# A change to a kernel

A Trainium2 kernel in raw Bass for eight cores. Each change is traced through the code before it is run; then its result is given, and at the end why.

## The inputs

From the reference program:

~~~python
D_MODEL = 1024
BATCH = 16
SEQ = 256
DEPTH = 2
DEC_BATCH = 2
DEC_SEQ = 4096
PAST_LEN = 512
GRID_W = 64
N_ADA = 6
D_FF = 4 * D_MODEL
EPS = 1e-6
NEG_INF = -1e30
Q_BLOCK = 128
ROPE_THETA = 10000.0
POOL_WIDTH = D_MODEL // 2
POOL_WINDOWS = (2, 4, 8, 16)
N_POOL_GROUPS = len(POOL_WINDOWS)
POOL_GROUP = POOL_WIDTH // N_POOL_GROUPS
MLA_HEADS = 8
MLA_NOPE = 64
MLA_ROPE = 32
MLA_QK = MLA_NOPE + MLA_ROPE
MLA_V = 64
Q_LORA = 256
KV_LORA = 128
SPLIT0 = (POOL_WIDTH, POOL_WIDTH + Q_LORA, POOL_WIDTH + Q_LORA + KV_LORA)
IN0_WIDTH = POOL_WIDTH + Q_LORA + KV_LORA + MLA_ROPE
OUT0_WIDTH = POOL_WIDTH + MLA_HEADS * MLA_V
NA_HEADS = 16
NA_HEAD_DIM = D_MODEL // NA_HEADS
NA_KH = 8
NA_KW = 16
def setup_inputs(seed: int = 0) -> dict:
    key = jax.random.key(seed)
    keys = jax.random.split(key, 48)
    counter = [0]
    def nk():
        counter[0] += 1
        return keys[counter[0] - 1]
    def nrm(shape, s=1.0):
        return s * jax.random.normal(nk(), shape, jnp.float32)
    def dense(shape, fan_in, s=1.0):
        return nrm(shape, s * fan_in ** -0.5)
    def gain(shape):
        return 1.0 + nrm(shape, 0.05)
    return {
        "x_prompt": nrm((BATCH, SEQ, D_MODEL)),
        "x_sample": nrm((DEC_BATCH, DEC_SEQ, D_MODEL)),
        "cache_l0_mla_ckv": nrm((DEC_BATCH, PAST_LEN, KV_LORA)),
        "cache_l0_mla_krope": nrm((DEC_BATCH, PAST_LEN, MLA_ROPE)),
        "cache_l1_na_k": nrm((DEC_BATCH, PAST_LEN, NA_HEADS, NA_HEAD_DIM)),
        "cache_l1_na_v": nrm((DEC_BATCH, PAST_LEN, NA_HEADS, NA_HEAD_DIM)),
        "c": nrm((DEC_BATCH, D_MODEL)),
        "c_ctx": nrm((D_MODEL,)),
        "w_ada_l0": dense((D_MODEL, N_ADA * D_MODEL), D_MODEL, 0.5),
        "b_ada_l0": nrm((N_ADA * D_MODEL,), 0.02),
        "norm_mix_l0": gain((D_MODEL,)),
        "norm_mlp_l0": gain((D_MODEL,)),
        "w_mlp1_l0": dense((D_MODEL, D_FF), D_MODEL),
        "w_mlp2_l0": dense((D_FF, D_MODEL), D_FF),
        "w_in_l0": dense((D_MODEL, IN0_WIDTH), D_MODEL),
        "q_lora_norm_l0": gain((Q_LORA,)),
        "kv_lora_norm_l0": gain((KV_LORA,)),
        "w_q_up_l0": dense((Q_LORA, MLA_HEADS * MLA_QK), Q_LORA),
        "w_kv_up_l0": dense((KV_LORA, MLA_HEADS * (MLA_NOPE + MLA_V)), KV_LORA),
        "mla_q_norm_l0": gain((MLA_QK,)),
        "mla_k_norm_l0": gain((MLA_QK,)),
        "w_pool_l0": dense((N_POOL_GROUPS, POOL_GROUP, POOL_GROUP), POOL_GROUP),
        "pool_scale_l0": gain((POOL_WIDTH,)),
        "w_out_l0": dense((OUT0_WIDTH, D_MODEL), OUT0_WIDTH),
        "w_ada_l1": dense((D_MODEL, N_ADA * D_MODEL), D_MODEL, 0.5),
        "b_ada_l1": nrm((N_ADA * D_MODEL,), 0.02),
        "norm_mix_l1": gain((D_MODEL,)),
        "norm_mlp_l1": gain((D_MODEL,)),
        "w_mlp1_l1": dense((D_MODEL, D_FF), D_MODEL),
        "w_mlp2_l1": dense((D_FF, D_MODEL), D_FF),
        "w_in_l1": dense((D_MODEL, 3 * D_MODEL), D_MODEL),
        "na_q_norm_l1": gain((NA_HEAD_DIM,)),
        "na_k_norm_l1": gain((NA_HEAD_DIM,)),
        "rel_bias_l1": nrm((NA_HEADS, 2 * NA_KH - 1, 2 * NA_KW - 1), 0.2),
        "w_out_l1": dense((D_MODEL, D_MODEL), D_MODEL),
    }
~~~

## The kernel

This version passes the check below. Parts that the changes do not touch are left out, as marked.

~~~python
import numpy as np
from contextlib import ExitStack
import concourse.bass as bass
import concourse.mybir as mybir
from concourse.bass_utils import run_bass_kernel_spmd
F32 = mybir.dt.float32
BF16 = mybir.dt.bfloat16
AF = mybir.ActivationFunctionType
ALU = mybir.AluOpType
AXX = mybir.AxisListType.X
D = 1024
EPS = 1e-6
# ... lines 13 to 23 left out
        self.sem, self.marks, self.known, self.step = sem, marks, known, step
# ... lines 25 to 29 left out
    def at(self, *key):
        return self.marks[key] if self.known else self.step
# ... lines 32 to 45 left out
def na_chunks():
    out = []
    for m in range(12):
        ra, rb = na_rows(2 * m), na_rows(2 * m + 1)
        out.append((m, min(ra[0], rb[0]) if rb else ra[0], max(ra[1], rb[1]) if rb else ra[1]))
# ... lines 51 to 55 left out
A_ADD, G_ADD = (0, 1, 3, 4, 6, 7), (2, 5)
N_ORDER, N_SLOT = (2, 0, 1, 3, 4, 5, 6, 7), (0, 1, 2, 0, 1, 2, 0, 1)
def a_add(name):
    if name[0] == "c":
        return tuple(range(8))
    return N_ORDER if name == "p" else A_ADD
# ... lines 62 to 69 left out
def pool_parts(b):
# ... lines 71 to 73 left out
    for wt in range(4 * (b - 1) - 1, min(4 * b, 11) + 1):
        out.append((16 if wt < 0 else 4 + wt, {2: 3, 9: 4}.get(wt, 0), (wt - 4 * (b - 1)) * 128))
    return out
def band_cut(g, b, kind, first):
    half = WINS[g] // 2
    lo, hi = first - (half - 1), first + 128 + half
    if b == 0:
        s = first // 256 * 256
# ... lines 82 to 87 left out
def tasks(g):
    h, u = unit(g)
    out = []
    j, r = divmod(u, 6)
    if h == 0 and j < 8:
        kb = KBO[j + 2]
        if r == 0:
            out.append(("K", 0, kb))
        elif r < 5:
            out.append(("V", kb * 4 + r - 1))
        elif j % 2 == 1:
            out.append(("Q", 1, j // 2))
    if h and h < 7 and u in (10, 22, 34, 46):
        out.append(("Q", h + 1, (u - 10) // 12))
    if h % 2 == 1 and h < 7 and r == 2 and 1 <= j <= 8:
        out.append(("K", h // 2 + 1, KBO[j - 1]))
# ... lines 104 to 113 stand in the diff
def ada_piece(n):
    n += 4
    return n // 12, n % 12
PRO = [("Q", 0, 1), ("K", 0, 0), ("Q", 0, 2), ("K", 0, 1), ("Q", 0, 3)] + [("V", t) for t in range(8)] + [("Q", 0, 0)]
PRO_BANK = (7, 0, 6, 1, 2)
PREP = list(PRO)
for g_ in range(8 * UNITS):
    PREP += [t for t in tasks(g_) if t[0] != "A" or t[2] == 0]
PREP_AT = {(k[:2] if k[0] in "AT" else k): i for i, k in enumerate(PREP)}
def prep_bank(key):
    i = PREP_AT[key]
    return PRO_BANK[i % 5] if i < len(PRO) else 7
def prep_before(key):
    i = PREP_AT[key]
    if i < len(PRO):
        return PREP[i - 5] if i >= 5 else None
# ... lines 130 to 132 left out
def emit(book, known):
    nc = bass.Bass("TRN2", target_bir_lowering=False)
    def din(name, shape):
        return nc.dram_tensor(name, list(shape), F32, kind="ExternalInput").ap()
    def dout(name, shape):
        return nc.dram_tensor(name, list(shape), F32, kind="ExternalOutput").ap()
# ... lines 139 to 177 left out
    with ExitStack() as st:
        psum = st.enter_context(nc.psum_tensor("psum", [128, 4096], F32))
# ... lines 180 to 272 left out
        ntmp[0].append(put("tmp_m3", 512))
        top[0] = X0
        KTL.append([put("KTL%d" % (2 + i), NTOK, BF16) for i in range(2)])
        QTL.append([put("QTL%d" % (2 + i), 1536, BF16) for i in range(2)])
        PL, E32 = [put("PL%d" % i, 1024, BF16) for i in range(4)], [put("E%d" % i, 1024) for i in range(2)]
        T1 = [put("T%d" % i, 1024) for i in range(2)]
# ... lines 279 to 281 left out
        ag_f.append([put("act1_%d" % i, 4 * 1536, BF16) for i in range(2)])
        mtmp.append([put("relu1_%d" % i, 512) for i in range(2)])
        assert top[0] <= R0
        top[0] = R4
        mh_f.append(put("h_mlp1", 8 * 1536, BF16))
        nsq.append(put("sq_m1", 4096, BF16))
        ntmp.append([put("tmp_m1%d" % i, 512) for i in range(3)])
        nrs.append([put("rs_m1%d" % i, 512) for i in range(2)])
# ... lines 290 to 314 left out
        xr_in, out_mm, out_ev = [sig("xr_in%d" % i, 16) for i in range(4)], sig("out_mm"), sig("out_ev")
        m1, relu, asq, m2, m2_ev = sig("m1"), sig("relu"), sig("asq"), sig("m2"), sig("m2_ev")
# ... lines 317 to 322 left out
        ev1, d_ln, d_rc, nr1, l_o, l_oe = sig("ev1"), sig("d_ln"), sig("d_rc"), sig("nr1"), sig("l_o"), sig("l_oe")
        y_st = sig("y_st", 16)
        segs = {0: [(tb * 512, NB[tb], cond_of(tb)) for tb in range(4)], 1: [(0, 512, 0), (512, 512, 1), (1024, 512, 1)]}
        def mlp_bufs(layer):
            ns = len(segs[layer])
# ... lines 328 to 330 left out
            return ns, hv, ag
# ... lines 332 to 335 left out
        for layer in range(2):
# ... lines 337 to 339 left out
            ns, hv, _ = mlp_bufs(layer)
            for si, (c0, n, cd) in enumerate(segs[layer]):
                NORMS["m%d.%d" % (layer, si)] = (XT[layer][:, :, c0:c0 + n], hv[:, :, si * 512:si * 512 + n], n, layer, 4, 3, cd, nsq[layer], ntmp[layer], nrs[layer],
# ... lines 343 to 371 left out
        def z_use(key, bank):
            ZUSE.append((key, bank))
        for i, name in enumerate(BLK):
            if name in KB_OF:
                EUSE.append(("k", i))
                RS2.append(("k", i))
            if i < 4:
                EUSE.append(("q", i))
                RS2.append(("q", i))
# ... lines 381 to 390 left out
            if kstat_at(i) is not None:
                STAT += [("k", kstat_at(i), a) for a in range(4)]
                EUSE.append(("r", kstat_at(i)))
                for a in range(4):
                    z_use(("k", kstat_at(i), a), 4 + a % 2)
            if 1 <= i <= 4:
                for t in range(4 * i - 4, 4 * i):
                    for half in range(2):
                        z_use(("qs", t, half), 6 - t % 2 * 2 + half)
                    STAT.append(("q", t))
            if i in (6, 7):
                EUSE.append(("tr", "q" if i == 6 else 0))
        EUSE.append(("r", 9))
# ... lines 404 to 414 left out
        W_ORDER = [w % g for g in range(8) for w in ("m1.0.%d", "m2.0.%d")]
        W_ORDER += ["qk.0", "v.0", "qk.1", "v.1", "qk.2", "v.2", "qk.3", "v.3", "wo.0", "wo.1"]
        W_ORDER += [w % g for g in range(8) for w in ("m1.1.%d", "m2.1.%d")]
# ... lines 418 to 481 left out
        def tasks1(g):
            c, s = divmod(g, 22)
            out = []
            if c and s < 3:
                out.append((("st", "ln", "ev")[s], c) + KQ1[6])
# ... lines 487 to 489 left out
            if r == 0:
                if j >= 2:
                    out.append(("ev", c + 1) + KQ1[j - 2])
                if j:
                    out.append(("sq", c + 1) + KQ1[j - 1])
                if c < 6 and 1 <= j <= 4:
                    out.append(("ve", c // 2 + 1, (c % 2) * 4 + j - 1))
            if r == 1 and j:
                out.append(("st", c + 1) + KQ1[j - 1])
            if r < 2 and j < 7:
                out.append(("kq", c + 1) + KQ1[j] + (r,))
            if r == 2:
                if j:
                    out.append(("ln", c + 1) + KQ1[j - 1])
                if c < 6 and j < 4:
                    out.append(("va", c // 2 + 1, (c % 2) * 4 + j))
# ... lines 506 to 508 left out
        for g_ in range(176):
            for t_ in tasks1(g_):
                if t_[0] == "st":
                    B7.append(t_)
                elif t_[0] == "va":
                    B7.append(("v",) + t_[1:])
# ... lines 515 to 572 left out
        def tensor(eng):
            def mm(out, lhsT, rhs, start, stop):
                return eng.matmul(out, lhsT=lhsT, rhs=rhs, start=start, stop=stop)
            def norm(name):
                n, sqb, bank = NORMS[name][2], NORMS[name][7], NORMS[name][10]
                sqv = sqb[:, 0:8 * n].rearrange("p (c t) -> p c t", c=8)
                i = N_AT[name]
                if i and NORMS[N_LIST[i - 1]][10] == bank:
                    eng.wait_ge(n_ln.sem, n_ln.at(N_LIST[i - 1]))
                for c in range(8):
                    if c in A_SQ:
                        eng.wait_ge(n_sqa.sem, n_sqa.at(name, c))
                    else:
                        eng.wait_ge(n_sqg.sem, n_sqg.at(name, c))
                    t = mm(PB[bank][:, 0:n], ones_b, sqv[:, c, :], c == 0, c == 7)
                t.then_inc(n_ss.sem, n_ss.up(name))
# ... lines 589 to 703 left out
            def pool(g):
# ... lines 705 to 714 left out
                for b in range(4):
# ... lines 716 to 718 left out
                    for n, (tile, kind, first) in enumerate(parts):
                        k0, k1, c0, c1 = band_cut(g, b, kind, first)
# ... lines 721 to 739 left out
            def ada_mms(m, lo, hi):
                layer, pc = m // 12, m % 12
                bank = PB[7] if m >= 4 else PB[4 + m % 2]
                if lo == 0:
                    eng.wait_ge(w_in[ada_slot(m)].sem, w_in[ada_slot(m)].at("ada", m))
                for kc in range(lo, hi):
                    t = mm(bank[0:2, :], csb[:, kc, :], ada_w[ada_slot(m)][:, kc, :], kc == 0, kc == 7)
                if hi == 8:
                    t.then_inc(ada_mm.sem, ada_mm.up(m))
# ... lines 749 to 754 left out
            def prep_free(key):
# ... lines 756 to 777 left out
                elif p[0] == "A":
                    eng.wait_ge(ada_row.sem, ada_row.at(p[1] + 4))
                elif p[0] == "T":
# ... lines 781 to 783 left out
            def prep(task):
                kind = task[0]
                if kind == "K":
                    _, p, kb = task
                    prep_free(task)
                    t = mm(PB[prep_bank(task)], wkvup[:, p * 128:(p + 1) * 128], ckvn[:, blk(kb)], True, True)
                    t.then_inc(pk_mm.sem, pk_mm.up(p, kb))
                elif kind == "V":
                    t_ = task[1]
                    prep_free(task)
                    t = mm(PB[prep_bank(task)], ckvn[:, t_ * 128:(t_ + 1) * 128], wkvup[:, 512:1024], True, True)
                    t.then_inc(pv_mm.sem, pv_mm.up(t_))
                elif kind == "Q":
                    _, h, tb = task
                    prep_free(task)
                    for kc in range(2):
                        t = mm(PB[prep_bank(task)][:, 0:NB[tb]], wqup[:, kc, h * 128:(h + 1) * 128], qln[:, kc, own(tb)], kc == 0, kc == 1)
                    t.then_inc(pq_mm.sem, pq_mm.up(h, tb))
                elif kind == "A":
# ... lines 803 to 809 stand in the diff
                    h = task[1]
                    g = h * UNITS + UNITS - 1
                    prep_free(task)
                    for s in range(2):
                        for c in range(2):
                            t = mm(PB[7][:, s * 256:(s + 1) * 256], v_ones(h, 16 + 2 * s + c), PT[g % 3][:, (2 * s + c) * 256:(2 * s + c + 1) * 256],
                                   c == 0, c == 1)
                    t.then_inc(pv.sem, pv.up(g))
            def scores(g):
                h, u = unit(g)
                p, hh = divmod(h, 2)
                j = u // 6
                if u % 6 == 0:
                    eng.wait_ge(pk_ev.sem, pk_ev.at(p, KBO[j]))
                    eng.wait_ge(pk_ro.sem, pk_ro.at(p, KBO[j]))
                if u == 0:
# ... lines 826 to 841 left out
                    b = q0 // 512 - 1
                    if h and t_ == 0:
                        eng.wait_ge(raw_ev.sem, raw_ev.at(h - 1, b + 1))
                    if h == 0 and b in (0, 2):
                        if t_ == 8:
                            eng.wait_ge(a_one.sem, a_one.at())
                        if t_ < 8:
                            eng.wait_ge(pv_eva.sem, pv_eva.at(t_))
                        else:
                            eng.wait_ge(pv_evd.sem, pv_evd.at(t_))
                    t = mm(PB[b][:, 0:n], v_ones(h, t_), PT[g % 3][:, col:col + n], t_ == 0, t_ == 39)
                t.then_inc(pv.sem, pv.up(g))
            def mlp(layer):
                ns, hv, ag = mlp_bufs(layer)
                def up(g):
                    w1n = "m1.%d.%d" % (layer, g)
# ... lines 858 to 869 stand in the diff
                            t.then_inc(m1.sem, m1.up(layer, i))
                def down(g):
                    w2n = "m2.%d.%d" % (layer, g)
                    w2 = wview(w2n, 4, 1024)
                    eng.wait_ge(w_sig(w2n).sem, w_sig(w2n).at(w2n))
                    for si in range(ns):
                        eng.wait_ge(asq.sem, asq.at(layer, (g * ns + si) * 4 + 3))
                        n = segs[layer][si][1]
                        for m in range(8):
                            i = (g * ns + si) * 8 + m
                            if i >= 4:
                                eng.wait_ge(m2_ev.sem, m2_ev.at(layer, i - 4))
                            for j in range(4):
                                t = mm(PB[4 + i % 4][:, 0:n], w2[:, j, m * 128:(m + 1) * 128], ag[g % 2][:, j, si * 512:si * 512 + n], j == 0, j == 3)
                            t.then_inc(m2.sem, m2.up(layer, i))
                        if layer == 0 and g == 7 and si:
                            norm("c%d" % (si - 1))
# ... lines 887 to 894 left out
            for m in range(4):
                if m >= 2:
                    eng.wait_ge(ada_row.sem, ada_row.at(m - 2))
                ada_mms(m, 0, 8)
# ... lines 899 to 901 left out
                if m == 0:
                    norm("p")
            for i, name in enumerate(BLK):
                if i and i + 1 < len(BLK):
                    norm(BLK[i + 1])
# ... lines 907 to 910 left out
                if i == 0:
                    norm("w0")
# ... lines 913 to 952 left out
                for task in tasks(g):
                    prep(task)
            eng.wait_ge(wo_in.sem, wo_in.at(1))
            for tb in range(4):
                if tb == 0:
                    eng.wait_ge(mx_ev.sem, mx_ev.at(3, 3))
                eng.wait_ge(nrm.sem, nrm.at(7, tb))
                for m in range(8):
                    i = tb * 8 + m
                    if i >= 4:
                        eng.wait_ge(out_ev.sem, out_ev.at((i - 4) // 8, (i - 4) % 8))
                    for k in range(8):
                        rhs = po[:, k, own(tb)] if k < 4 else attn[:, k - 4, own(tb)]
                        t = mm(PB[3 + i % 4][:, 0:NB[tb]], wout[k // 4][:, k % 4, m * 128:(m + 1) * 128], rhs, k == 0, k == 7)
                    t.then_inc(out_mm.sem, out_mm.up(tb, m))
                if tb == 0:
# ... lines 969 to 975 stand in the diff
                i = KQ_AT[key]
                w = wview("qk.%d" % (c // 2), 8, 512)
                cols, n, _ = kq_cols(kind, j)
                col = (c % 2) * 256 + (128 if kind == "k" else 0)
                if lo == 0:
                    if kq_before(i):
                        eng.wait_ge(l_ev.sem, l_ev.at(*kq_before(i)))
                    if (kind, j) == ("k", 0):
                        wn = "qk.%d" % (c // 2)
                        eng.wait_ge(w_sig(wn).sem, w_sig(wn).at(wn))
                for kc in range(lo, hi):
                    t = mm(kq_bank(*key)[:, 0:n], w[:, kc, col:col + 128], hT1[:, kc, cols], kc == 0, kc == 7)
                if hi == 8:
                    t.then_inc(l_p.sem, l_p.up(*key))
            def kq_ones(c, kind, j):
                key = (c, kind, j)
# ... lines 992 to 1081 left out
            for tb in range(4):
# ... lines 1083 to 1085 left out
                if tb == 0:
                    norm("c3")
# ... lines 1088 to 1109 left out
                        kq_mm(*task[1:4], 4 * task[4], 4 * task[4] + 4)
                    elif task[0] == "va":
                        v_mm(task[1], task[2], 0)
                        v_mm(task[1], task[2], 1)
            values1(175)
            for n in range(2):
                eng.wait_ge(w_sig("wo.%d" % n).sem, w_sig("wo.%d" % n).at("wo.%d" % n))
            for qi in range(3):
                eng.wait_ge(nr1.sem, nr1.at(7, qi))
                for m in range(8):
                    i = qi * 8 + m
                    if i >= 4:
                        eng.wait_ge(l_oe.sem, l_oe.at((i - 4) // 8, (i - 4) % 8))
                    for k in range(8):
                        w = wview("wo.%d" % (k // 4), 4, 1024)
                        t = mm(PB[i % 4], w[:, k % 4, m * 128:(m + 1) * 128], attn1[:, k, blk(qi)], k == 0, k == 7)
# ... lines 1126 to 1132 stand in the diff
                return eng.scalar_tensor_tensor(out=out, in0=in0, scalar=scalar, in1=in1, op0=op0, op1=op1)
            def mul(out, a, b):
                return eng.tensor_tensor(out=out, in0=a, in1=b, op=ALU.mult)
            def norm(name, order=N_ORDER):
                x, _, n, layer, a, _, cd, _, tm, rss, _ = NORMS[name]
                eng.wait_ge(n_rs.sem, n_rs.at(name))
                for c in order:
                    p = tmp_before(name, c)
                    if p:
                        h_done(eng, *p)
                    t = stt(tm[N_SLOT[c]][:, 0:n], x[:, c, :], MOD(layer, a, cd)[:, c:c + 1],
                            rss[N_AT[name] % 2][:, 0:n], ALU.mult, ALU.mult)
                    t.then_inc(n_t.sem, n_t.up(name, c))
            def norm_c(name, c):
                x, _, n, layer, a, _, cd, _, tm, rss, _ = NORMS[name]
                eng.wait_ge(n_rs.sem, n_rs.at(name))
# ... lines 1149 to 1244 left out
            def prep(task):
# ... lines 1246 to 1263 left out
                elif kind == "Q":
                    _, h, tb = task
                    i, bank, q = Q_AT[task], PB[prep_bank(task)], QT[h % 2]
                    if h >= 2:
                        eng.wait_ge(s_mm.sem, s_mm.at((h - 1) * UNITS - 1))
                    eng.wait_ge(pq_mm.sem, pq_mm.at(h, tb))
                    eng.wait_ge(rq_in[i % 2].sem, rq_in[i % 2].at(i))
                    if tb == 0:
                        t = stt(q[0:96, blk(0)], bank[0:96, :], V_GQ[0:96, :], RQ[i % 2][0:96, :], ALU.mult, ALU.mult)
                        t.then_inc(pq_t.sem, pq_t.up(h, tb))
                        return
                    j, n = P_AT[task], NB[tb]
                    stt(q[0:64, own(tb)], bank[0:64, 0:n], V_GQ[0:64, :], RQ[i % 2][0:64, 0:n], ALU.mult, ALU.mult)
                    eng.wait_ge(rp_in[j % 2].sem, rp_in[j % 2].at(j))
                    if j:
                        eng.wait_ge(pq_ro.sem, pq_ro.at(*P_USE[j - 1][1:]))
# ... lines 1280 to 1286 stand in the diff
                    ada_sum(m)
                    if m % 12 == 11:
                        eng.wait_ge(ada_add.sem, ada_add.at(m))
                        if m // 12:
                            gains(1, 1, V_NMIX[1])
                        gains(m // 12, 4, V_NMLP[m // 12])
            def evacuate(h, qb):
                g = h * UNITS + (UNITS - 2 if qb else UNITS - 1)
                eng.wait_ge(pv.sem, pv.at(g))
                if h:
                    eng.wait_ge(nrm.sem, nrm.at(h - 1, qb))
                n = NB[qb]
                eng.tensor_copy(out=raw[qb][:, 0:n], in_=PB[qb - 1 if qb else 7][:, 0:n]).then_inc(raw_ev.sem, raw_ev.up(h, qb))
            def normalize(h, qb):
                v, o, n = slice(64 * (h % 2), 64 * (h % 2) + 64), slice(64 - 64 * (h % 2), 128 - 64 * (h % 2)), NB[qb]
                eng.wait_ge(raw_ev.sem, raw_ev.at(h, qb))
# ... lines 1303 to 1305 left out
                eng.reciprocal(out=rden[v, 0:n], in_=raw[qb][o, 0:n]).then_inc(rec.sem, rec.up(h, qb))
                eng.wait_ge(rec.sem, rec.at(h, qb))
                t = mul(attn[v, h // 2, own(qb)], raw[qb][v, 0:n], rden[v, 0:n])
                t.then_inc(nrm.sem, nrm.up(h, qb))
            def add_x(out, ps, layer, kind, cd, m):
                return stt(out, ps, MOD(layer, kind, cd)[:, m:m + 1], out, ALU.mult, ALU.add)
            def mlp(layer):
                ns, _, ag = mlp_bufs(layer)
                def up(g):
                    for si in range(ns):
                        if g >= 2:
                            eng.wait_ge(m2.sem, m2.at(layer, ((g - 2) * ns + si) * 8 + 7))
                        for j in range(4):
                            i = (g * ns + si) * 4 + j
                            eng.wait_ge(relu.sem, relu.at(layer, i))
                            n = segs[layer][si][1]
# ... lines 1322 to 1327 stand in the diff
                            i = (g * ns + si) * 8 + m
                            eng.wait_ge(m2.sem, m2.at(layer, i))
                            if g:
                                eng.wait_ge(m2_ev.sem, m2_ev.at(layer, i - 8 * ns))
                            t = add_x(XT[layer][:, m, c0:c0 + n], PB[4 + i % 4][:, 0:n], layer, 5, cd, m)
                            t.then_inc(m2_ev.sem, m2_ev.up(layer, i))
                            if layer == 0 and g == 7 and si >= 2 and m >= 4:
                                norm_c("c%d" % (si - 2), C_DVE[m - 4])
                up(0)
                for g in range(1, 8):
                    up(g)
                    down(g - 1)
                down(7)
            eng.wait_ge(c_pool.sem, c_pool.at("ident"))
            eng.tensor_copy(out=ident_b, in_=ident_f).then_inc(c_dve.sem, c_dve.up())
            for m in range(4):
# ... lines 1344 to 1351 left out
            norm("p")
            for i, name in enumerate(BLK):
                if i == 4:
                    norm("o0", N_ORDER[:5])
                    k_stat(2)
                    norm("o0", N_ORDER[5:])
                elif i + 1 < len(BLK):
                    norm(BLK[i + 1])
# ... lines 1360 to 1392 left out
                        evacuate(h - 1, qb)
                    evacuate(h - 1, 0)
                for task in tasks(g):
                    prep(task)
                if h and u in NRM_UNIT:
                    normalize(h - 1, NRM_UNIT[u])
            for qb in (1, 2, 3, 0):
                evacuate(7, qb)
            for qb in (0, 1, 2, 3):
                normalize(7, qb)
            eng.wait_ge(ada_add.sem, ada_add.at("g", 0, 4))
            for tb in range(4):
                eng.wait_ge(xr_in[tb].sem, xr_in[tb].at())
                for m in range(8):
                    eng.wait_ge(out_mm.sem, out_mm.at(tb, m))
                    t = add_x(xT[:, m, own(tb)], PB[3 + (tb * 8 + m) % 4][:, 0:NB[tb]], 0, 2, cond_of(tb), m)
# ... lines 1409 to 1415 stand in the diff
                    norm_c(name, c)
            def kq_evac(c, kind, j):
                key = (c, kind, j)
                i = KQ_AT[key]
                rs, bank = rs1[i % 3], kq_bank(*key)
                _, n, cols = kq_cols(kind, j)
                eng.wait_ge(l_rs.sem, l_rs.at(*key))
                if c >= 2 and (kind, j) == ("k", 0):
                    eng.wait_ge(s1.sem, s1.at((c - 1) * 22 - 1))
                if c == 1 and (kind, j) == ("k", 0):
                    eng.wait_ge(x_sp.sem, x_sp.at(3))
                if (kind, j) == ("k", 0):
                    if c:
                        eng.wait_ge(l_kst.sem, l_kst.at(c - 1))
                    stt(kf, bank, V_NGK, rs, ALU.mult, ALU.mult).then_inc(l_kf.sem, l_kf.up(c))
                g = V_NGK if kind == "k" else V_NGQ
# ... lines 1432 to 1491 left out
                    elif task[0] == "ve":
                        v_evac1(*task[1:])
                if kind == "l":
                    tabled(g)
                if g % 22 in (17, 20):
                    normalize1(c, 0 if g % 22 == 17 else 1)
                if g % 22 == 5 and c:
                    normalize1(c - 1, 2)
            evacuate1(7, 1, 2)
            normalize1(7, 2)
            for qi in range(3):
                eng.wait_ge(x_re[qi].sem, x_re[qi].at())
                for m in range(8):
                    eng.wait_ge(l_o.sem, l_o.at(qi, m))
                    t = add_x(xT1[:, m, blk(qi)], PB[(qi * 8 + m) % 4], 1, 2, 0 if qi == 0 else 1, m)
# ... lines 1507 to 1513 stand in the diff
                if bias is None:
                    return eng.activation(out=out, in_=in_, func=func, scale=scale)
                return eng.activation(out=out, in_=in_, func=func, bias=bias, scale=scale)
            def x_ready(name):
                if name in BLK:
                    i = BLK.index(name)
                    eng.wait_ge(x_in[i % 2].sem, x_in[i % 2].at(name))
                elif name[:2] == "m0":
                    eng.wait_ge(out_ev.sem, out_ev.at(int(name[3]), 7))
                elif name[0] == "c":
                    eng.wait_ge(m2_ev.sem, m2_ev.at(0, 231 + 8 * int(name[1])))
                elif name[:2] == "m1":
                    eng.wait_ge(l_oe.sem, l_oe.at(int(name[3]), 7))
            def norm_sq(name):
                x, _, n, _, _, _, _, sqb, _, _, _ = NORMS[name]
                sqv = sqb[:, 0:8 * n].rearrange("p (c t) -> p c t", c=8)
                x_ready(name)
                if N_AT[name]:
                    eng.wait_ge(n_ss.sem, n_ss.at(N_LIST[N_AT[name] - 1]))
                for c in A_SQ:
                    act(sqv[:, c, :], x[:, c, :], AF.Square).then_inc(n_sqa.sem, n_sqa.up(name, c))
            def norm_rs(name):
                _, _, n, _, _, _, _, _, _, rss, bank = NORMS[name]
                i = N_AT[name]
                rsv = rss[i % 2][:, 0:n]
                eng.wait_ge(n_ss.sem, n_ss.at(name))
                if i >= 2:
                    scaled(eng, N_LIST[i - 2])
                act(rsv, PB[bank][:, 0:n], AF.Ln, bias=eps_t[:, 0:1], scale=1.0 / D).then_inc(n_ln.sem, n_ln.up(name))
                eng.wait_ge(n_ln.sem, n_ln.at(name))
                act(rsv, rsv, AF.Exp, scale=-0.5).then_inc(n_rs.sem, n_rs.up(name))
            def norm_add(name, only=None):
                _, h, n, layer, ga, sh, cd, _, tm, _, _ = NORMS[name]
                if name in BLK and BLK.index(name) >= 2 and only in (None, A_ADD[:1], A_ADD[:2]):
                    h_free(eng, BLK.index(name) - 2)
                if name == "c0":
                    eng.wait_ge(m1.sem, m1.at(0, 127))
                for c in a_add(name) if only is None else only:
                    if name[0] == "c":
                        scale = 1.0
                        if c in C_DVE:
                            eng.wait_ge(n_t.sem, n_t.at(name, c))
                        else:
                            eng.wait_ge(n_tg.sem, n_tg.at(name, c))
                            scale = MOD(layer, ga, cd)[:, c:c + 1]
                        t = act(h[:, c, :], tm[c_slot(c)][:, 0:n], AF.Identity, bias=MOD(layer, sh, cd)[:, c:c + 1], scale=scale)
                        t.then_inc(n_ha.sem, n_ha.up(name, c))
                        continue
                    eng.wait_ge(n_t.sem, n_t.at(name, c))
                    t = act(h[:, c, :], tm[N_SLOT[c]][:, 0:n], AF.Identity, bias=MOD(layer, sh, cd)[:, c:c + 1])
                    t.then_inc(n_ha.sem, n_ha.up(name, c))
            def kv_sq(i, part):
                if part:
# ... lines 1567 to 1637 left out
                    eng.wait_ge(r_add.sem, r_add.at(3 if key == 0 else 9))
                act(v, v, AF.Ln, bias=eps_t[:, 0:1], scale=1.0 / 96).then_inc(c_ln.sem, c_ln.up(key))
                eng.wait_ge(c_ln.sem, c_ln.at(key))
                act(v, v, AF.Exp, scale=-0.5).then_inc(c_rs.sem, c_rs.up(key))
            def v_evac(t_):
                eng.wait_ge(pv_mm.sem, pv_mm.at(t_))
                t = eng.copy(out=v_heads(t_), in_=PB[prep_bank(("V", t_))].rearrange("p (a c d) -> p a c d", a=4, c=2))
                t.then_inc(pv_eva.sem, pv_eva.up(t_))
            def mlp(layer):
                ns = len(segs[layer])
                for g in range(8):
                    for si in range(ns):
                        for j in range(4):
                            i = (g * ns + si) * 4 + j
                            eng.wait_ge(m1.sem, m1.at(layer, i))
                            if i >= 2:
# ... lines 1654 to 1659 stand in the diff
            norm_sq("p")
            norm_rs("p")
            eng.wait_ge(ada_add.sem, ada_add.at(3))
            norm_add("p")
            for i, name in enumerate(BLK):
                after = BLK[i + 1] if i + 1 < len(BLK) else None
                if i == 0:
                    norm_sq("w0")
                elif after:
                    norm_rs(after)
                if name in KB_OF:
                    kv_sq(i, 0)
                if i == 0:
                    kv_sq(0, 1)
                    q_sq(0, 0)
                    q_sq(0, 1)
                    norm_rs("w0")
                if after:
                    norm_add(after, A_ADD[:2])
# ... lines 1679 to 1683 left out
                if after:
                    norm_add(after, A_ADD[2:3])
                if 0 < i < 4:
                    q_sq(i, 0)
                if after:
                    norm_add(after, A_ADD[3:4])
# ... lines 1690 to 1693 left out
                if after:
                    norm_add(after, A_ADD[4:])
# ... lines 1696 to 1701 left out
                if i + 2 < len(BLK):
                    norm_sq(BLK[i + 2])
# ... lines 1704 to 1717 left out
                    close(0)
            eng.wait_ge(pd_mm.sem, pd_mm.at(3, 3))
            act(Vh[:, 0:V_EARLY, :, 64:128], ones_b[:, 0:64].unsqueeze(1).unsqueeze(1).to_broadcast([128, V_EARLY, 4, 64]), AF.Copy).then_inc(
                a_one.sem, a_one.up())
            k_stat(9)
            for task in PRO[5:]:
                if task[0] == "V":
                    v_evac(task[1])
            close(1)
            for g in range(8 * UNITS):
                b = s_bank(g)
                eng.wait_ge(s_mm.sem, s_mm.at(g))
                if g >= 3:
                    eng.wait_ge(pv.sem, pv.at(g - 3))
                out, src = PT[g % 3], psum[:, b * 512:b * 512 + 1024]
                if unit(g)[1] < UNITS - 1 and unit(g)[1] % 3 == 2:
# ... lines 1734 to 1743 stand in the diff
                key = (c, kind, j)
                i, n = KQ_AT[key], kq_cols(kind, j)[1]
                eng.wait_ge(l_p.sem, l_p.at(*key))
                if i >= 2:
                    eng.wait_ge(l_ss.sem, l_ss.at(*KQS[i - 2]))
                act(sqp[i % 2][:, 0:n], kq_bank(*key)[:, 0:n], AF.Square).then_inc(l_sq.sem, l_sq.up(*key))
            def kq_rs(c, kind, j):
                key = (c, kind, j)
                i, n = KQ_AT[key], kq_cols(kind, j)[1]
                rs = rs1[i % 3][:, 0:n]
                eng.wait_ge(l_ss.sem, l_ss.at(*key))
                if i >= 3:
                    eng.wait_ge(l_ev.sem, l_ev.at(*KQS[i - 3]))
                act(rs, st_bank(*key)[:, 0:n], AF.Ln, bias=eps_t[:, 0:1], scale=1.0 / 64).then_inc(l_ln.sem, l_ln.up(*key))
                eng.wait_ge(l_ln.sem, l_ln.at(*key))
# ... lines 1759 to 1772 left out
            norm_sq("c0")
            for tb in range(4):
                if tb < 3:
                    norm_rs("c%d" % tb)
                    norm_sq("c%d" % (tb + 1))
                    norm_add("c%d" % tb)
            kq_sq(0, "k", 0)
            norm_rs("c3")
            kq_sq(0, "q", 0)
            for tb in range(4):
# ... lines 1783 to 1788 left out
                if tb < 2:
                    norm_add("c3", range(4 * tb, 4 * tb + 4))
            table(0)
            eng.wait_ge(x_sp.sem, x_sp.at(3))
            for g in range(176):
# ... lines 1794 to 1799 left out
                    dst = E32[le % 2][:, 0:width1(kind, qb, n)]
                else:
                    if g >= 4:
                        eng.wait_ge(pv1.sem, pv1.at(g - 4))
                    dst = PL[g % 4]
                act(dst, src, AF.Exp, scale=SC1).then_inc(e1.sem, e1.up(g))
                for task in tasks1(g):
                    if task[0] == "sq":
                        kq_sq(*task[1:])
                    elif task[0] == "ln":
                        kq_rs(*task[1:])
                if i == 7 and 2 * c + hh < 15:
                    table(2 * c + hh + 1)
                if g % 22 in (16, 19):
                    den(c, 0 if g % 22 == 16 else 1)
                if g % 22 == 4 and c:
# ... lines 1816 to 1825 stand in the diff
            def mul(out, a, b):
                return eng.tensor_tensor(out=out, in0=a, in1=b, op=ALU.mult)
            def norm_sq(name):
                x, _, n, _, _, _, _, sqb, _, _, _ = NORMS[name]
                sqv = sqb[:, 0:8 * n].rearrange("p (c t) -> p c t", c=8)
                if name in BLK:
                    i = BLK.index(name)
                    eng.wait_ge(x_in[i % 2].sem, x_in[i % 2].at(name))
                elif name[:2] == "m0":
                    eng.wait_ge(out_ev.sem, out_ev.at(int(name[3]), 7))
                elif name[0] == "c":
                    eng.wait_ge(m2_ev.sem, m2_ev.at(0, 231 + 8 * int(name[1])))
                elif name[:2] == "m1":
                    eng.wait_ge(l_oe.sem, l_oe.at(int(name[3]), 7))
                if N_AT[name]:
                    eng.wait_ge(n_ss.sem, n_ss.at(N_LIST[N_AT[name] - 1]))
                for c in G_SQ:
                    mul(sqv[:, c, :], x[:, c, :], x[:, c, :]).then_inc(n_sqg.sem, n_sqg.up(name, c))
# ... lines 1844 to 1851 left out
            def norm_add(name):
                _, h, n, layer, _, sh, cd, _, tm, _, _ = NORMS[name]
                if name in BLK and BLK.index(name) >= 2:
                    h_free(eng, BLK.index(name) - 2)
                for c in G_ADD:
                    eng.wait_ge(n_t.sem, n_t.at(name, c))
                    t = eng.tensor_scalar(out=h[:, c, :], in0=tm[N_SLOT[c]][:, 0:n], scalar1=MOD(layer, sh, cd)[:, c:c + 1],
                                          scalar2=None, op0=ALU.add)
                    t.then_inc(n_hg.sem, n_hg.up(name, c))
# ... lines 1861 to 1874 left out
            def prep(task):
# ... lines 1876 to 1896 left out
                elif kind == "T" and task[1] + 6 < 24:
                    ada_load(task[1] + 6)
                elif kind == "T":
# ... lines 1900 to 1913 left out
            def weight_done(name):
                if name[:2] == "m1":
                    layer, g = int(name[3]), int(name[5])
                    eng.wait_ge(m1.sem, m1.at(layer, (g + 1) * 4 * len(segs[layer]) - 1))
# ... lines 1918 to 1926 left out
            def mlp(layer, lo, hi):
                for g in range(lo, hi):
                    weight("m1.%d.%d" % (layer, g), d_mlp1[layer][:, g * 512:(g + 1) * 512].rearrange("(c p) n -> p c n", p=128))
# ... lines 1930 to 1944 left out
            norm_sq("p")
# ... lines 1946 to 1954 left out
            norm_sq("w0")
            for i, name in enumerate(BLK):
                if i + 1 < len(BLK):
                    norm_add(BLK[i + 1])
                if i + 2 < len(BLK):
                    norm_sq(BLK[i + 2])
# ... lines 1961 to 1978 left out
            norm_sq("m0.0")
            for tb in range(4):
                if tb < 3:
                    norm_sq("m0.%d" % (tb + 1))
                norm_add("m0.%d" % tb)
# ... lines 1984 to 2007 left out
            norm_sq("c0")
            for tb in range(4):
                if tb < 3:
                    norm_sq("c%d" % (tb + 1))
# ... lines 2012 to 2039 left out
            for si in range(3):
                norm_sq("m1.%d" % si)
                if si:
                    norm_add("m1.%d" % (si - 1))
            norm_add("m1.2")
            mlp(1, 1, 8)
        def sync(eng):
# ... lines 2047 to 2173 left out
            for si, (c0, out, col) in enumerate(STORES):
                eng.wait_ge(m2_ev.sem, m2_ev.at(1, (21 + si) * 8 + 7))
                eng.dma_start(out=out[:, :, col:col + 512], in_=xT1[:, :, c0:c0 + 512]).then_inc(y_st.sem, y_st.up(si))
# ... lines 2177 to 2190 left out
def _pvec(v, n):
    return np.ascontiguousarray(np.asarray(v, np.float32).reshape(n, 128).T)
# ... lines 2193 to 2203 left out
def _band(first, last):
    out = []
    for w in WINS:
        half = w // 2
        a = np.zeros((128, 128 + w - 1), np.float32)
        for j in range(128):
            for o in range(j - half + 1, j + half + 1):
                lo, hi = o - half, o - half + w
                n = min(hi, 128) - lo if last else hi - (max(lo, 0) if first else lo)
                a[j, o + half - 1] = 1.0 / n - (1.0 if o == j else 0.0)
        out.append(a)
    return np.concatenate(out, axis=1)
def _prep_inputs(inp):
# ... lines 2217 to 2273 left out
    for core in range(8):
# ... lines 2275 to 2296 left out
        m["cache_ckvT"] = np.ascontiguousarray(g["cache_l0_mla_ckv"][b].T)
        m["cache_kropeT"] = np.ascontiguousarray(g["cache_l0_mla_krope"][b].T)
        pm = np.ones((128, 17), f32)
        pm[:, 4:16] = np.repeat(inside, 64).reshape(12, 128).T
# ... lines 2301 to 2314 left out
        maps.append(m)
    return maps
_NC_CACHE = {}
def kernel(**inputs):
# ... lines 2319 to 2328 left out
    ckv = np.concatenate([R[c]["ckv_new"].T.reshape(2, 256, 128) for c in range(8)], axis=0)
    kr = np.concatenate([R[c]["krope_new"].T.reshape(2, 256, 32) for c in range(8)], axis=0)
# ... lines 2331 to 2334 left out
~~~

## The check

Each version is built for the chip and then run in the instruction-level simulator with its race detector on. The run must end, and the outputs must be finite and agree with the reference within bounds. A version can fail by a data race, a semaphore race, a deadlock, NaN or inf, wrong values, a read of memory that it has not written, or a refusal by the build. The simulator fills memory that was never written with NaN and refuses most reads of bytes that still belong to an earlier tile. The race detector takes semaphore waits and drains, with what follows from them, as order. Queue order serves between TensorE's matmuls and transposes, except in the row-tile case below; on another engine it does not order a compute instruction's write after an earlier compute instruction's read, whatever the distance. It also counts as data races, when nothing orders them, two engines on one PSUM bank and 32-partition quadrant, reads included; two matmuls from different row tiles of one tiling mode into one bank and quadrant; and two Pool instructions in which different Q7 cores both read or both write the same 16 partitions, the cores being counted from each operand's start partition. A wait on an engine's compute instruction covers its earlier compute instructions. Most reads of SBUF or PSUM bytes last written under another tensor's name are refused, padding included.

## Change 1, to the kernel above

~~~diff
--- before.py
+++ after.py
@@ -104,10 +104,10 @@
     if h % 2 == 0 and h and u in (2, 8):
         out.append(("K", h // 2, KBO[8 if u == 2 else 9]))
     if 1 <= h <= 5:
-        first = 3 if h % 2 else 12
+        first = 4 if h % 2 else 13
         k, part = divmod(u - first, 12)
-        if u >= first and k < 4 and part < 5:
-            out.append(("A" if part < 4 else "T", (h - 1) * 4 + k, part))
+        if u >= first and k < 4 and part < 4:
+            out.append(("A" if part < 3 else "T", (h - 1) * 4 + k, part))
     if u == UNITS - 1:
         out.append(("P", h))
     return out
@@ -803,7 +803,7 @@
                     _, n, part = task
                     if part == 0:
                         prep_free(task[:2])
-                    ada_mms(n + 4, 2 * part, 2 * part + 2)
+                    ada_mms(n + 4, 3 * part, min(3 * part + 3, 8))
                 elif kind == "T":
                     ada_turn(task[1] + 4)
                 else:
@@ -858,12 +858,18 @@
                     w1 = wview(w1n, 8, 512)
                     eng.wait_ge(w_sig(w1n).sem, w_sig(w1n).at(w1n))
                     for si in range(ns):
+                        if g == 0 and si == 1:
+                            norm("m%d.%d" % (layer, ns - 1))
                         if g == 0:
                             h_ready(eng, "m%d.%d" % (layer, si))
                         for j in range(4):
                             i = (g * ns + si) * 4 + j
                             if i >= 4:
                                 eng.wait_ge(relu.sem, relu.at(layer, i - 4))
+                            elif layer:
+                                eng.wait_ge(l_oe.sem, l_oe.at(2, 4 + i))
+                            elif i == 3:
+                                eng.wait_ge(out_ev.sem, out_ev.at(3, 4))
                             n = segs[layer][si][1]
                             for c in range(8):
                                 t = mm(PB[i % 4][:, 0:n], w1[:, c, j * 128:(j + 1) * 128], hv[:, c, si * 512:si * 512 + n], c == 0, c == 7)
@@ -969,7 +975,6 @@
                     eng.wait_ge(raw_ev.sem, raw_ev.at(7, 0))
                 if tb:
                     norm("m0.%d" % (tb - 1))
-            norm("m0.3")
             mlp(0)
             def kq_mm(c, kind, j, lo, hi):
                 key = (c, kind, j)
@@ -1126,7 +1131,6 @@
                     t.then_inc(l_o.sem, l_o.up(qi, m))
                 if qi:
                     norm("m1.%d" % (qi - 1))
-            norm("m1.2")
             mlp(1)
         def vector(eng):
             def stt(out, in0, scalar, in1, op0, op1):
@@ -1280,7 +1284,7 @@
                     stt(rotA[LO, 0:n], bank[LO, 0:n], V_GQ[LO, :], RP[j % 2][LO, 0:n], ALU.mult, ALU.mult)
                     t = stt(rotB[LO, 0:n], bank[RO, 0:n], V_GQS[RO, :], RP[j % 2][RO, 0:n], ALU.mult, ALU.mult)
                     t.then_inc(pq_t.sem, pq_t.up(h, tb))
-                elif kind == "A" and task[2] == 3:
+                elif kind == "A" and task[2] == 2:
                     ada_row_copy(task[1] + 4)
                 elif kind == "T":
                     m = task[1] + 4
@@ -1322,6 +1326,8 @@
                             r = mtmp[layer][i % 2][:, 0:n]
                             t = mul(ag[g % 2][:, j, si * 512:si * 512 + n], r, r)
                             t.then_inc(asq.sem, asq.up(layer, i))
+                            if g == 0 and si == 1 and j < 3:
+                                norm("m%d.%d" % (layer, ns - 1), N_ORDER[3 * j:3 * j + 3])
                 def down(g):
                     for si, (c0, n, cd) in enumerate(segs[layer]):
                         for m in range(8):
@@ -1409,7 +1415,6 @@
                     t.then_inc(out_ev.sem, out_ev.up(tb, m))
                 if tb:
                     norm("m0.%d" % (tb - 1))
-            norm("m0.3")
             mlp(0)
             for name in ("c2", "c3"):
                 for c in C_DVE:
@@ -1507,7 +1512,6 @@
                     t.then_inc(l_oe.sem, l_oe.up(qi, m))
                 if qi:
                     norm("m1.%d" % (qi - 1))
-            norm("m1.2")
             mlp(1)
         def scalar(eng):
             def act(out, in_, func, bias=None, scale=1.0):
@@ -1654,6 +1658,10 @@
                                 eng.wait_ge(asq.sem, asq.at(layer, i - 2))
                             n = segs[layer][si][1]
                             act(mtmp[layer][i % 2][:, 0:n], PB[i % 4][:, 0:n], AF.Relu).then_inc(relu.sem, relu.up(layer, i))
+                            if g == 0 and si == 1 and j:
+                                norm_add("m%d.%d" % (layer, ns - 1), A_ADD[2 * j - 2:2 * j])
+                        if g == 0 and si == 0:
+                            norm_rs("m%d.%d" % (layer, ns - 1))
             eng.wait_ge(cond_in.sem, cond_in.at())
             act(csb, cond_f.rearrange("p (c k) -> p c k", k=2), AF.Silu).then_inc(silu.sem, silu.up())
             eng.wait_ge(c_pool.sem, c_pool.at("all"))
@@ -1734,10 +1742,9 @@
                     out, src = out[:, 0:896].rearrange("p (k q) -> p k q", k=2), src.rearrange("p (k q) -> p k q", k=2)[:, :, 0:448]
                 act(out, src, AF.Exp, scale=SC0).then_inc(s_exp.sem, s_exp.up(g))
             norm_sq("m0.0")
-            for tb in range(4):
+            for tb in range(3):
                 norm_rs("m0.%d" % tb)
-                if tb < 3:
-                    norm_sq("m0.%d" % (tb + 1))
+                norm_sq("m0.%d" % (tb + 1))
                 norm_add("m0.%d" % tb)
             mlp(0)
             def kq_sq(c, kind, j):
@@ -1816,10 +1823,9 @@
                     den(c - 1, 2)
             den(7, 2)
             norm_sq("m1.0")
-            for si in range(3):
+            for si in range(2):
                 norm_rs("m1.%d" % si)
-                if si < 2:
-                    norm_sq("m1.%d" % (si + 1))
+                norm_sq("m1.%d" % (si + 1))
                 norm_add("m1.%d" % si)
             mlp(1)
         def gpsimd(eng):
~~~

### Trace

1. Hunks in order.
- tasks: ada parts go from four of 2 chunks to three of 3, 3 and 2; `first` becomes 4/13; the turn is part 3. Bank 7.
- Tensor prep: `ada_mms(n + 4, 3 * part, min(3 * part + 3, 8))`.
- Tensor `up`: last norm (m0.3, m1.2) issued at g 0, si 1; new waits on `l_oe` or `out_ev` for i < 4, banks 0-3.
- Two tensor hunks remove the old norm calls.
- Vector prep: row copy at part 2.
- Vector `up`: norm slices of `N_ORDER` after the squares of si 1; two hunks remove the old calls.
- Scalar mlp: `norm_rs` after si 0, `norm_add` pairs in si 1; the two loops before mlp lose their last trip.

2. Are all eight chunks covered once? Part 0 gives 0-2, part 1 gives 3-5, part 2 gives `min(9, 8)`, so 6-7. `lo == 0` takes the weight wait at part 0 and `hi == 8` increments `ada_mm` at part 2. Start is kc 0, stop kc 7. The group is whole.

3. Does anything enter bank 7 between the parts? Odd h: A at u 4-6, 16-18, 28-30, 40-42, T at 7, 19, 31, 43. K falls at 8, 14, 20, ..., 50 and Q at 10, 22, 34, 46. Even h: A at 13-15, 25-27, 37-39, 49-51, T at 16, 28, 40, 52; K at 2 and 8. No task falls inside a span. "P" comes at the head's last unit. `PREP` keeps only part 0 of A, so its order is unchanged and `prep_free` has the same predecessors.

4. Does the Vector copy move? Old part 3 sat at u = 3 + 3 = 6 for odd h and 12 + 3 = 15 for even h; new part 2 sits at 4 + 2 = 6 and 13 + 2 = 15. T also stays at 7 and 16. The copy waits in omitted lines; its place relative to the final chunk is the same unit as before.

5. Which bank does the moved norm write? The bank field of `NORMS` is omitted. In the passing version the norm was followed directly by up(0), whose i = 0..3 waited for the first segment's h, not for the last norm's `n_ln`. A bank in 0-3 would have been overwritten without order before Scalar's Ln, so the bank lies in 4-7. For layer 0 the output product uses banks 3-6, and `raw_ev.at(7, 0)`, the evacuation of bank 7, is waited for at tb 0 close to the first norm. That points at bank 7.

6. Can down(0) overwrite that bank before Ln reads it? `down` writes `PB[4 + i % 4]` with no wait for i < 4 except its weight's and `asq`. Take layer 0: the asq waited for at si 0 is index 3, which does not prove the moved norm's Ln complete. However down reads after the whole of up(0) on Tensor's queue (Vector's printed order is up(0), up(1), down(0); Tensor's own calls are in omitted lines). Up(0) at its last si executes `h_ready` for m0.3. That needs the adds, which need `n_t`, which needs `n_rs`, which follows `n_ln`. The bank is free by then. Banks 4-6 were read by `out_ev` (3,5)-(3,7); the squares of m0.3 wait for `out_ev.at(3, 7)`, so the same chain covers them.

7. The old norm also protected banks 0-3; are the new waits exact? Layer 0: out product i = 28 is bank 3 + 0 = 3, which is tb 3, m 4. `elif i == 3` waits `out_ev.at(3, 4)`: exact. Banks 0-2 last held P·V and were copied by `evacuate(7, 1..3)`; Tensor waited for `nrm.at(7, tb)`, which follows `raw_ev`. Layer 1: products 20-23 lie in banks 0-3, qi 2, m 4-7. `l_oe.at(2, 4 + i)` matches i = 0..3 one for one. Keys have the form used by `up(tb, m)` and `up(qi, m)`. PSUM is guarded by bank, as the Trainium skill's PSUM page requires.

8. Does Tensor stall for ever at si 1? `norm("m0.3")` needs the squares. Scalar's loop trip tb 2 issues `norm_sq("m0.3")` before mlp; it needs `n_ss` of m0.2, issued by Tensor at tb 3, and `out_ev(3,7)`. Vector issues all of tb 3 and norm m0.2 before mlp. Pool squares m0.3 at tb 2. Scalar's first four relus need m1 0-3 (si 0 only), and asq 0 and 1. Then `norm_rs` waits `n_ss`, issued before any si 1 matmul. No cycle.

9. The interleave in si 1, traced by temporary slots. Vector: asq 4, then c 2, 0, 1 (slots 2, 0, 1); these wait for m0.2's c 5, 6, 7, finished by Pool and by Scalar before its mlp. Scalar: relu 5 needs m1 5 and asq 3, then adds 0, 1. Vector: asq 5, then c 3, 4, 5, waiting for adds 0 and 1 (Scalar, already past relu 5) and Pool's add 2. Scalar: relu 6 needs asq 4, then adds 3, 4. Vector: asq 6, then c 6, 7, waiting for adds 3, 4. Scalar: relu 7 needs asq 5, then adds 6, 7. Vector: asq 7. Each wait points backward. `N_ORDER[6:9]` yields 6, 7, and the three add slices are all of `A_ADD`; increment order per semaphore is as before. Layer 1, ns = 3: the same pattern at si 1, with h wanted at si 2.

10. Does Pool hold a weight behind its late `norm_add`? Tensor's up(0) now has to start before Pool's add of m0.3 can finish, so weight m1.0.0 must be issued earlier. In layer 1 `mlp(1, 1, 8)` stands after `norm_add("m1.2")`, which leaves group 0 to an earlier call. For layer 0 the call is in omitted lines; the `lo, hi` arguments fit the same split, but the place is not shown. Up(1)'s weight is not needed for the norm.

11. Buffers: Relu outputs and activations are now written while the norm's squares, temporaries and scales are live. Layer 1: `act1`, `relu1` end before R0 by assertion, while `h_mlp1`, `sq_m1`, `tmp_m1`, `rs_m1` start at R4; the region constants are omitted, the two groups are placed separately. Layer 0's placement is mostly omitted. Against buffers of the output product the first relu waits for m1 0, and that wait covers Tensor's earlier reads.

12. Does Vector's later write to x race with its own norm read? `down` si 3 writes `XT[0]` after `m2`, which follows `h_ready` of m0.3, hence `n_t`. Ordered by semaphores. The scale slot is guarded by `scaled` for two norms back, and all operands keep their engines and shapes.

13. Weighing: no printed line shows a fault. What stays open is layer 0's buffer placement (a race if shared) and the place of Pool's first weight (a deadlock if late). The riskiest new access is up(0)'s write of bank 3 while Vector still evacuates, closed by `out_ev.at(3, 4)`; the later reuse of the norm's bank is closed by `h_ready` of the last segment. The forecast is a pass.

Verdict before the run: it passes the check (chance of passing: 82 in 100).

### Result

The version passed the check. It also gave the right result on a Trainium2 chip.

## Why change 1 passed

A near version failed with a data race:

~~~text
PsumBankConflict: PSUM bank conflict (core 0): PE WRITE(psum) and the earlier DVE READ(psum) both use PSUM bank 3, partitions 0-31, and nothing orders them: the earlier instruction is DVE instruction #604 and engine PE is only synchronized with DVE instructions through #603.
[cut]
~~~

From that version to this one:

~~~diff
--- before.py
+++ after.py
@@ -867,4 +867,8 @@
                             if i >= 4:
                                 eng.wait_ge(relu.sem, relu.at(layer, i - 4))
+                            elif layer:
+                                eng.wait_ge(l_oe.sem, l_oe.at(2, 4 + i))
+                            elif i == 3:
+                                eng.wait_ge(out_ev.sem, out_ev.at(3, 4))
                             n = segs[layer][si][1]
                             for c in range(8):
~~~

The easiest break is in PSUM. Removing Tensor's `norm("m0.3")` before `mlp(0)` removes a wait as well: that norm needs the squares, which wait for `out_ev.at(3, 7)`, so every `add_x` of the output product had finished before the first MLP matmul. The norm now comes at `g == 0 and si == 1`, after i = 0 to 3.

The output product uses `PB[3 + i % 4]`, banks 3 to 6; `up` writes banks 0 to 3. Only bank 3 overlaps. Its last product is i = 28, tb 3, m 4. Tensor's last product, i = 31, waits only for `out_ev.at(3, 3)`. The new `out_ev.at(3, 4)` at i = 3 closes the gap.

The near version lacks these waits. Its message has PE writing bank 3 while DVE #604 reads it, with PE ordered only through #603. Those are likely the `add_x` of (3, 4) and (3, 3).

In layer 1 both loops use `PB[i % 4]`, so all four banks overlap; `l_oe.at(2, 4 + i)` covers products 20 to 23. A layer 1 fault alone is not run. The message decides the race; the skill's PSUM page gives the same bank-by-quadrant rule for the chip.

The trace in hindsight. Step 7 decided it: it recounts the last users of banks 0 to 3 and finds `out_ev.at(3, 4)` and `l_oe.at(2, 4 + i)` exact; the near run confirms the bank 3 part. Step 5's bank 7 for the moved norm is a guess, since the bank field is left out, though its range 4 to 7 follows from printed lines. Steps 10 and 11 rest on left-out lines. For the simulated run the pass settles their two doubts: Pool issues the first weight in time, and no race from layer 0's buffer placement is reported.

To carry over. When a norm is moved behind the first matmuls that follow it, list the evacuations its waits had implied, and check that for each bank those matmuls now write first, a wait there or an earlier one still covers that bank's last reader.
